# A change to a kernel

A Trainium2 kernel in Tile for eight cores. Each change is traced through the code before it is run; then its result is given, and at the end why.

## The inputs

From the reference program:

~~~python
D_MODEL = 1024
BATCH = 1
SEQ = 256
DEPTH = 2
ATTN_WIDTH = D_MODEL // 2
ATTN_HEAD_DIM = 64
ATTN_HEADS = ATTN_WIDTH // ATTN_HEAD_DIM
MOBA_BLOCK = 256
MOBA_TOPK = 3
Q_CHUNK = 128
SSD_INNER = D_MODEL // 2
SSD_HEAD_DIM = 64
SSD_HEADS = SSD_INNER // SSD_HEAD_DIM
SSD_GROUPS = 2
SSD_STATE = 128
SSD_CONV = 4
SSD_CHUNK = 256
SSD_CONV_CH = SSD_INNER + 2 * SSD_GROUPS * SSD_STATE
IN_COLS = 3 * ATTN_WIDTH + SSD_INNER + SSD_CONV_CH + SSD_HEADS
MIX_WIDTH = ATTN_WIDTH + SSD_INNER
CONF_KERNEL = 31
FFN_HIDDEN = -(-8 * D_MODEL // (3 * 256)) * 256
N_EVEN = (DEPTH + 1) // 2
N_ODD = DEPTH // 2
DN_ALPHA = (2 * DEPTH) ** 0.25
DN_BETA = (8 * DEPTH) ** -0.25
LN_EPS = 1e-5
RMS_EPS = 1e-5
kernel_name = 'moba_mamba2_conformer_deepnorm_hybrid'
_first_inputs = setup_float32
_narrow_inputs = setup_float32
~~~

The reference program's inputs, by name, type and shape, before any split over the cores:

~~~text
x: bfloat16 [1, 256, 1024]
mix_w_in: bfloat16 [1, 1024, 3080]
ssd_conv_w: bfloat16 [1, 4, 1024]
ssd_conv_b: bfloat16 [1, 1024]
ssd_dt_bias: bfloat16 [1, 8]
ssd_a_log: bfloat16 [1, 8]
ssd_d: bfloat16 [1, 8]
ssd_norm_w: bfloat16 [1, 512]
mix_w_out: bfloat16 [1, 1024, 1024]
conv_w_pw1: bfloat16 [1, 1024, 2048]
conv_b_pw1: bfloat16 [1, 2048]
conv_dw_w: bfloat16 [1, 31, 1024]
conv_dw_b: bfloat16 [1, 1024]
conv_ln_g: bfloat16 [1, 1024]
conv_ln_b: bfloat16 [1, 1024]
conv_w_pw2: bfloat16 [1, 1024, 1024]
conv_b_pw2: bfloat16 [1, 1024]
ffn_w_gate: bfloat16 [2, 1024, 2816]
ffn_w_up: bfloat16 [2, 1024, 2816]
ffn_w_down: bfloat16 [2, 2816, 1024]
ln_mix_g: bfloat16 [2, 1024]
ln_mix_b: bfloat16 [2, 1024]
ln_ffn_g: bfloat16 [2, 1024]
ln_ffn_b: bfloat16 [2, 1024]
~~~

## The kernel

This version passes the check below.

~~~python
import ml_dtypes
import numpy as np
import concourse.bass as bass
from concourse import mybir
AF = mybir.ActivationFunctionType
ALU = mybir.AluOpType
AX = mybir.AxisListType
BF = mybir.dt.bfloat16
F32 = mybir.dt.float32
ALL8 = ("core_a", "core_b", "hbm")
GROUPS = [list(range(8))]
ALPHA = 4 ** 0.25
EPS = 1e-5
NEG = -1e30
A_HI = 1.4140625
def input_shard_spec():
    return {
        "ssd_dt_bias": (None, ALL8),
        "ssd_a_log": (None, ALL8),
        "ssd_d": (None, ALL8),
        "conv_dw_w": (None, None, ALL8),
        "conv_dw_b": (None, ALL8),
        "ffn_w_gate": (None, None, ALL8),
        "ffn_w_up": (None, None, ALL8),
        "ffn_w_down": (None, ALL8, None),
    }
def _tables(nc):
    j = np.arange(256)
    slopes = np.stack([(2.0 ** (2 - h)) * j for h in range(8)]).astype(ml_dtypes.bfloat16)
    return nc.inline_tensor(slopes, name="k_slopes")
def kernel(tc, ins, outs):
    nc = tc.nc
    with tc.sbuf_pool(name="sb", bufs=1) as sb, tc.psum_pool(name="ps", bufs=1) as pp:
        with tc.manual_schedule():
            _body(tc, nc, ins, outs[0], sb, pp)
def _body(tc, nc, ins, out, sb, pp):
    pe, act, dve, pool, sp = nc.tensor, nc.scalar, nc.vector, nc.gpsimd, nc.sync
    t_slopes = _tables(nc)
    def S(name, shape, dtype=BF):
        return sb.tile(shape, dtype, name=name)
    def P(tag, shape, dtype=F32, name=None):
        return pp.tile(shape, dtype, name=name or tag, tag=tag)
    def acc(o, l, r, start=False, stop=False):
        pe.matmul(o, l, r, start=start, stop=stop, skip_group_check=True)
    w_in = ins["mix_w_in"]
    ones_m = S("ones_m", [128, 128])
    dve.memset(ones_m[:], 1.0 / 1024)
    warm_src = S("warm_src", [128, 256])
    dve.memset(warm_src[:], 0.0)
    zero_b = S("zero_b", [128, 128])
    dve.memset(zero_b[:], 0.0)
    zero_f = S("zero_f", [128, 128], F32)
    dve.memset(zero_f[:], 0.0)
    ones32 = S("ones32", [128, 128], F32)
    dve.memset(ones32[:], 1.0)
    ones_g = S("ones_g", [128, 128])
    dve.memset(ones_g[:], 1.0 / 256)
    eps_t = S("eps_t", [128, 2], F32)
    dve.memset(eps_t[:, 0:1], EPS)
    dve.memset(eps_t[:, 1:2], 1.0)
    q_aug = S("q_aug", [65, 256])
    k_aug = S("k_aug", [65, 256])
    dve.memset(q_aug[64:65, :], 0.125)
    cpad = S("cpad", [128, 259])
    dve.memset(cpad[:, 0:3], 0.0)
    hpad = S("hpad", [128, 286])
    dve.memset(hpad[:, 0:30], 0.0)
    pid_v = dve.partition_id()
    idblk = S("idblk", [128, 32])
    pwarm = P("p7", [128, 256], name="pwarm")
    def warm(n):
        for _ in range(n):
            pe.matmul(pwarm[:], ones_m[:], warm_src[:], start=True, stop=True)
    x_sb = S("x_sb", [128, 2, 1024])
    for t in range(2):
        sp.dma_start(out=x_sb[:, t, :], in_=ins["x"][0, t * 128 : (t + 1) * 128, :])
    pid = sp.partition_id()
    pid_a = act.partition_id()
    wq = S("wq", [128, 8, 5, 64])
    vd = S("vd", [128, 8, 65])
    SRC = {"q": 0, "k": 1, "v": 2, "z": 3, "xs": 4, "bc": 5}
    def load_seg(eng, p, dst, src):
        eng.dma_start(
            out=dst,
            in_=w_in[0, :, bass.ds(p * 64 + SRC[src] * 512, 64)].rearrange("(k p) c -> p k c", p=128),
        )
    act.dma_start(
        out=vd[:, :, 64:65],
        in_=w_in[0, :, bass.ds(pid_a + 3072, 1)].rearrange("(k p) c -> p k c", p=128),
    )
    load_seg(act, pid_a, wq[:, :, 0, :], "bc")
    load_seg(act, pid_a, wq[:, :, 1, :], "xs")
    act.preload_act_table_set("natural_log_exp_and_others")
    cvr = S("cvr", [5, 128])
    sp.dma_start(
        out=cvr[0:4, :].rearrange("k (a c) -> k a c", a=2),
        in_=ins["ssd_conv_w"][0].rearrange("k (a c) -> k a c", a=2)[:, :, bass.ds(pid * 64, 64)],
    )
    sp.dma_start(
        out=cvr[4:5, :].rearrange("k (a c) -> k a c", a=2),
        in_=ins["ssd_conv_b"].rearrange("k (a c) -> k a c", a=2)[:, :, bass.ds(pid * 64, 64)],
    )
    load_seg(sp, pid, wq[:, :, 2, :], "k")
    load_seg(sp, pid, wq[:, :, 3, :], "q")
    load_seg(sp, pid, wq[:, :, 4, :], "z")
    load_seg(sp, pid, vd[:, :, 0:64], "v")
    scal = S("scal", [128, 3])
    for i, nm in enumerate(("ssd_dt_bias", "ssd_a_log", "ssd_d")):
        pool.dma_start(out=scal[:, i : i + 1], in_=ins[nm][0, :].partition_broadcast(128))
    ident = S("ident", [128, 128])
    neg_a = S("neg_a", [128, 128])
    neg_s = S("neg_s", [128, 128])
    tri32 = S("tri32", [128, 128], F32)
    ident32 = S("ident32", [128, 128], F32)
    def select(dst, src, op, fill, step):
        pool.affine_select(dst[:], src[:], [[step, 128]], compare_op=op, fill=fill, base=0, channel_multiplier=-step)
    select(ident, zero_b, ALU.not_equal, 1.0, -1)
    pid_p = pool.partition_id()
    select(tri32, ones32, ALU.is_ge, 0.0, 1)
    select(ident32, zero_f, ALU.not_equal, 1.0, -1)
    select(neg_s, zero_b, ALU.is_ge, NEG, 1)
    pool.dma_start(out=k_aug[64:65, :], in_=t_slopes[bass.ds(pid_p, 1), :])
    select(neg_a, zero_b, ALU.is_ge, NEG, -1)
    for b in range(4):
        pool.tensor_copy(idblk[32 * b : 32 * b + 32, :], ident[32 * b : 32 * b + 32, 32 * b : 32 * b + 32])
    vecA = S("vecA", [40, 128])
    vecB = S("vecB", [59, 128])
    dww = S("dww", [31, 128])
    for c in (0, 64):
        sp.dma_start(out=vecA[32:40, c : c + 64], in_=ins["ssd_norm_w"][0, :].rearrange("(r p) -> r p", p=64))
    sp.dma_start(out=vecA[0:16, :], in_=ins["ln_mix_g"][:, :].rearrange("l (c p) -> (l c) p", p=128))
    sp.dma_start(out=vecA[16:32, :], in_=ins["ln_mix_b"][:, :].rearrange("l (c p) -> (l c) p", p=128))
    sp.dma_start(out=vecB[0:16, :], in_=ins["ln_ffn_g"][:, :].rearrange("l (c p) -> (l c) p", p=128))
    sp.dma_start(out=vecB[16:32, :], in_=ins["ln_ffn_b"][:, :].rearrange("l (c p) -> (l c) p", p=128))
    sp.dma_start(out=vecB[32:40, :], in_=ins["conv_ln_g"][0, :].rearrange("(c p) -> c p", p=128))
    sp.dma_start(out=vecB[40:48, :], in_=ins["conv_ln_b"][0, :].rearrange("(c p) -> c p", p=128))
    def late_vectors():
        yield sp.dma_start(out=vecB[48:56, :], in_=ins["conv_b_pw2"][0, :].rearrange("(c p) -> c p", p=128))
        yield sp.dma_start(out=vecB[56:57, :], in_=ins["conv_b_pw1"][:, bass.ds(pid * 128, 128)])
        yield sp.dma_start(out=vecB[57:58, :], in_=ins["conv_b_pw1"][:, bass.ds(pid * 128 + 1024, 128)])
        yield sp.dma_start(out=vecB[58:59, :], in_=ins["conv_dw_b"][:, :])
        yield sp.dma_start(out=dww[:], in_=ins["conv_dw_w"][0, :, :])
    wo = S("wo", [128, 8, 1024])
    wo_src = ins["mix_w_out"][0]
    wg = [S(f"wgu{l}", [128, 8, 2, 352]) for l in range(2)]
    wd = [S(f"wd{l}", [128, 3, 1024]) for l in range(2)]
    wp1 = S("wp1", [128, 8, 2, 128])
    wp2 = S("wp2", [128, 8, 1024])
    def load_wo(r0, r1):
        for half in range(2):
            yield sp.dma_start(
                out=wo[64 * half : 64 * half + 64, r0:r1, :],
                in_=wo_src[half * 512 + r0 * 64 : half * 512 + r1 * 64, :].rearrange("(r p) c -> p r c", p=64),
            )
    def load_gu(l, k0, k1):
        for i, nm in enumerate(("ffn_w_gate", "ffn_w_up")):
            yield sp.dma_start(
                out=wg[l][:, k0:k1, i, :],
                in_=ins[nm][l, k0 * 128 : k1 * 128, :].rearrange("(k p) c -> p k c", p=128),
            )
    def load_wd(l):
        yield sp.dma_start(out=wd[l][:, 0:2, :], in_=ins["ffn_w_down"][l, 0:256, :].rearrange("(m p) c -> p m c", p=128))
        yield sp.dma_start(out=wd[l][0:96, 2, :], in_=ins["ffn_w_down"][l, 256:352, :])
    def load_wp1():
        for i in range(2):
            yield sp.dma_start(
                out=wp1[:, :, i, :],
                in_=ins["conv_w_pw1"][0, :, bass.ds(pid * 128 + i * 1024, 128)].rearrange("(k p) c -> p k c", p=128),
            )
    def load_wp2(k0, k1):
        yield sp.dma_start(
            out=wp2[:, k0:k1, :],
            in_=ins["conv_w_pw2"][0, k0 * 128 : k1 * 128, :].rearrange("(k p) c -> p k c", p=128),
        )
    def after(trigger, *gens):
        for g in gens:
            for d in g:
                tc.add_manual_dep(
                    d.ins,
                    trigger.ins.name,
                    mybir.DependencyInfo(mybir.DependencyClass.Sync, mybir.DependencyReason.DATA),
                    reason="pace",
                )
    bcact = S("bcact", [128, 256])
    bcall = S("bcall", [64, 2048])
    src1 = S("src1", [128, 8, 32])
    m1 = S("m1", [128, 8, 32])
    CUTS = ((0, 2, 8), (0, 2, 4, 8), (0, 2, 8))
    xg = [
        [S(f"xg{i}{j}", [128, 8, (b - a) * 32]) for j, (a, b) in enumerate(zip(c[:-1], c[1:]))]
        for i, c in enumerate(CUTS)
    ]
    xo = [S(f"xo{i}", [128, 8, 32]) for i in range(3)]
    PIECES = ((0, 4), (4, 2), (6, 2))
    prs = [[S(f"prs{l}{h}", [128, 8, n, 32]) for h, (_, n) in enumerate(PIECES)] for l in range(2)]
    prd = [[S(f"prd{l}{h}", [128, 8, n * 32]) for h, (_, n) in enumerate(PIECES)] for l in range(2)]
    csrc = S("csrc", [128, 256])
    cdst = S("cdst", [128, 8, 32])
    fin = S("fin", [32, 1024])
    fing = [S(f"fing{h}", [32, 8, 512]) for h in range(2)]
    shared1 = [bcall, m1, *xg[0], *prd[0], *xg[1]]
    shared2 = [cdst, *xg[2], *prd[1], *fing]
    g_reg = pe.partition_id() // 4
    warm(8)
    xT = S("xT", [128, 8, 256])
    for t in range(2):
        for h in range(2):
            pt = P(f"p{2 * t + h}", [128, 4, 128], BF, name=f"xTp{t}{h}")
            for k in range(4):
                kk = h * 4 + k
                pe.transpose(pt[:, k, :], x_sb[:, t, kk * 128 : (kk + 1) * 128], ident[:])
            (act.copy if h else dve.tensor_copy)(xT[:, h * 4 : h * 4 + 4, t * 128 : (t + 1) * 128], pt[:])
    warm(3)
    cvT = S("cvT", [128, 5], F32)
    scal32 = S("scal32", [128, 3], F32)
    dve.tensor_copy(scal32[:], scal[:])
    cdiag = S("cdiag", [128, 4, 128])
    dI = S("dI", [128, 64])
    a_hi = S("a_hi", [128, 128])
    a_lo = S("a_lo", [128, 128])
    xTown = S("xTown", [128, 8, 32])
    pdt = P("p5", [128, 2], name="pdt")
    for t in range(2):
        for k in range(8):
            pe.matmul(pdt[:, t : t + 1], xT[:, k, t * 128 : (t + 1) * 128], vd[:, k, 64:65], start=k == 0, stop=k == 7)
    ptc = P("p4", [128, 5], BF, name="ptc")
    pe.transpose(ptc[0:64, :], cvr[:, 64:128], ident[0:5, 0:5])
    pe.transpose(ptc[64:128, :], cvr[:, 0:64], ident[0:5, 0:5])
    dtw = S("dtw", [128, 12], F32)
    negA = S("negA", [128, 1], F32)
    act.activation(negA[:], scal32[:, 1:2], AF.Exp)
    act.activation(dtw[:, 0:2], pdt[:], AF.Abs, bias=scal32[:, 0:1])
    act.activation(dtw[:, 2:4], dtw[:, 0:2], AF.Exp, scale=-1.0)
    act.activation(dtw[:, 4:6], dtw[:, 2:4], AF.Ln, bias=eps_t[:, 1:2])
    act.preload_act_table_set("silu_and_others")
    dve.tensor_copy(cvT[:], ptc[:])
    for k in range(2):
        dve.tensor_scalar(cdiag[:, k, :], ident[:], cvT[:, k : k + 1], None, ALU.mult)
    dve.tensor_scalar(dtw[:, 6:8], pdt[:], scal32[:, 0:1], 0.0, ALU.add, ALU.max)
    for k in range(2, 4):
        dve.tensor_scalar(cdiag[:, k, :], ident[:], cvT[:, k : k + 1], None, ALU.mult)
    dve.tensor_tensor(dtw[:, 8:10], dtw[:, 6:8], dtw[:, 4:6], ALU.add)
    dt = dtw[:, 8:10]
    nadt = S("nadt", [128, 2], F32)
    dve.tensor_scalar(nadt[:], dt, negA[:, 0:1], None, ALU.mult)
    pac = P("p4", [128, 2], name="pac")
    pbx = P("p6", [128, 256], name="pbx")
    for k in range(8):
        pe.matmul(pbx[:], wq[:, k, 0:2, :].rearrange("p a b -> p (a b)"), xT[:, k, :], start=k == 0, stop=k == 7)
    dve.tensor_copy(cpad[:, 3:259], pbx[:])
    warm(3)
    pcv = P("p0", [128, 256], name="pcv")
    for k in range(4):
        pe.matmul(pcv[:], cdiag[:, k, :], cpad[:, k : k + 256], start=k == 0, stop=k == 3)
    bc_silu = act.activation(bcact[:], pcv[:], AF.Silu, bias=cvT[:, 4:5])
    act.preload_act_table_set("exp_and_others")
    pkq = P("p1", [128, 256], name="pkq")
    for k in range(8):
        pe.matmul(pkq[:], wq[:, k, 2:4, :].rearrange("p a b -> p (a b)"), xT[:, k, :], start=k == 0, stop=k == 7)
    pe.matmul(pac[:, 0:1], tri32[:], nadt[:, 0:1], start=True, stop=True)
    pe.matmul(pac[:, 1:2], ones32[:], nadt[:, 0:1], start=True, stop=False)
    pe.matmul(pac[:, 1:2], tri32[:], nadt[:, 1:2], start=False, stop=True)
    pxs = P("p3", [128, 2, 64], BF, name="pxs")
    for t in range(2):
        pe.transpose(pxs[:, t, :], bcact[64:128, t * 128 : (t + 1) * 128], ident[64:128, 64:128])
    dve.tensor_scalar(dI[64:128, :], ident[64:128, 64:128], scal32[64:128, 2:3], None, ALU.mult)
    dve.tensor_copy(k_aug[0:64, :], pkq[0:64, :])
    dve.tensor_scalar(q_aug[0:64, :], pkq[64:128, :], 0.125, None, ALU.mult)
    acs = S("acs", [128, 2], F32)
    dve.tensor_copy(acs[:], pac[:])
    nacb = S("nacb", [128, 2, 128], F32)
    dve.tensor_scalar(nacb[:], acs[:].unsqueeze(2).to_broadcast([128, 2, 128]), -1.0, None, ALU.mult)
    pS = P("p2", [128, 384], name="pS")
    pe.matmul(pS[:, 0:128], ident[:], neg_a[:], start=True, stop=False)
    pe.matmul(pS[:, 0:128], q_aug[:, 0:128], k_aug[:, 0:128], start=False, stop=True)
    pe.matmul(pS[:, 256:384], ident[:], neg_a[:], start=True, stop=False)
    pe.matmul(pS[:, 256:384], q_aug[:, 128:256], k_aug[:, 128:256], start=False, stop=True)
    pe.matmul(pS[:, 128:256], q_aug[:, 128:256], k_aug[:, 0:128], start=True, stop=True)
    pD = P("p4", [128, 384], name="pD")
    pe.matmul(pD[:, 0:128], nacb[:, 0, :], ident32[:], start=True, stop=False)
    pe.matmul(pD[:, 0:128], ident[:], neg_s[:], start=False, stop=True)
    pe.matmul(pD[:, 128:256], nacb[:, 1, :], ident32[:], start=True, stop=True)
    pe.matmul(pD[:, 256:384], nacb[:, 1, :], ident32[:], start=True, stop=False)
    pe.matmul(pD[:, 256:384], ident[:], neg_s[:], start=False, stop=True)
    pz = P("p6", [128, 256], name="pz")
    for k in range(8):
        pe.matmul(pz[64:128, :], wq[:, k, 4, :], xT[:, k, :], start=k == 0, stop=k == 7)
    nmx = S("nmx", [128, 2], F32)
    dve.reduce_max(nmx[:, 0:1], pS[:, 0:128], axis=AX.X, negate=True)
    dve.reduce_max(nmx[:, 1:2], pS[:, 128:384], axis=AX.X, negate=True)
    xst = S("xst", [128, 2, 64])
    for t in range(2):
        dve.tensor_scalar(xst[:, t, :], pxs[:, t, :], dt[:, t : t + 1], None, ALU.mult)
    v_sb = S("v_sb", [128, 2, 64])
    pr = S("pr", [128, 384])
    sm = S("sm", [128, 2], F32)
    dec = S("dec", [128, 384])
    act.activation(pr[:, 0:128], pS[:, 0:128], AF.Exp, bias=nmx[:, 0:1], accum_out=sm[:, 0:1])
    act.activation(pr[:, 128:384], pS[:, 128:384], AF.Exp, bias=nmx[:, 1:2], accum_out=sm[:, 1:2])
    act.activation(dec[:, 0:256], pD[:, 0:256], AF.Exp, bias=acs[:, 0:1])
    act.activation(dec[:, 256:384], pD[:, 256:384], AF.Exp, bias=acs[:, 1:2])
    zt = S("zt", [128, 256])
    zh = S("zh", [128, 256])
    zs = S("zs", [128, 256])
    act.activation(zt[64:128, :], pz[64:128, :], AF.Tanh, scale=0.5)
    act.activation(zh[64:128, :], pz[64:128, :], AF.Copy, scale=0.5)
    pv = P("p5", [128, 2, 64], name="pv")
    rs = S("rs", [128, 2], F32)
    prn = S("prn", [128, 384])
    pT = P("p2", [128, 384], BF, name="pT")
    pts = S("pts", [128, 384])
    src1f = src1[:].rearrange("p s t -> p (s t)")
    def collective(shared, n):
        return tc.collective(replica_groups=GROUPS, shared_outs=[t[:] for t in shared], sems=n)
    cur = {}
    def send(dst, src, acq, **kw):
        cc = cur["cc"]
        s = cc.sems[cur["i"]]
        cur["i"] += 1
        inc = cc.remote_dma_broadcast_einops(dst, src, remote_sem=s, **kw)
        cc.wait_inc(s, inc, acquire=[acq])
        return cc.last_trigger
    def allgather(dst, src, acq):
        return send(dst, src, acq, repeat="R p f -> S p R f")
    def alltoall(dst, src, acq):
        return send(dst, src, acq, rearrange="R p S f -> S p R f")
    with collective(shared1, 10) as cc:
        cur.update(cc=cc, i=0)
        allgather(bcall[:].rearrange("p (r f) -> p r f", r=8), bcact[0:64, :], bcall[:])
        after(bc_silu, load_wo(0, 2), load_wo(2, 4), load_wo(4, 6))
        pcb = P("p0", [128, 384], name="pcb")
        for i in range(2):
            pe.matmul(
                pcb[:, 0:256],
                bcall[:, bass.ds(g_reg * 512 + i * 256, 128)],
                bcall[:, bass.ds(g_reg * 512 + 1024 + i * 256, 256)],
                start=i == 0,
                stop=i == 1,
            )
        for i in range(2):
            pe.matmul(
                pcb[:, 256:384],
                bcall[:, bass.ds(g_reg * 512 + i * 256 + 128, 128)],
                bcall[:, bass.ds(g_reg * 512 + 1024 + i * 256 + 128, 128)],
                start=i == 0,
                stop=i == 1,
            )
        for t in range(2):
            for k in range(8):
                pe.matmul(pv[:, t, :], xT[:, k, t * 128 : (t + 1) * 128], vd[:, k, 0:64], start=k == 0, stop=k == 7)
        act.copy(v_sb[:], pv[:])
        act.preload_act_table_set("natural_log_exp_and_others")
        dve.reciprocal(rs[:, 0:1], sm[:, 0:1])
        dve.reciprocal(rs[:, 1:2], sm[:, 1:2])
        dve.tensor_scalar(prn[:, 0:128], pr[:, 0:128], rs[:, 0:1], None, ALU.mult)
        pn = dve.tensor_scalar(prn[:, 128:384], pr[:, 128:384], rs[:, 1:2], None, ALU.mult)
        for i in range(3):
            pe.transpose(pT[:, i * 128 : (i + 1) * 128], prn[:, i * 128 : (i + 1) * 128], ident[:])
        G = S("G", [128, 384])
        dve.tensor_tensor(G[:, 0:256], dec[:, 0:256], pcb[:, 0:256], ALU.mult)
        dve.tensor_tensor(G[:, 256:384], dec[:, 256:384], pcb[:, 256:384], ALU.mult)
        py = P("p1", [128, 256], name="py")
        acc(py[64:128, :], dI[64:128, :], bcact[64:128, :], start=True)
        acc(py[64:128, 0:128], xst[:, 0, :], G[:, 0:128], stop=True)
        acc(py[64:128, 128:256], xst[:, 0, :], G[:, 128:256])
        acc(py[64:128, 128:256], xst[:, 1, :], G[:, 256:384], stop=True)
        dve.tensor_copy(pts[:], pT[:])
        dve.scalar_tensor_tensor(zs[64:128, :], zt[64:128, :], 1.0, zh[64:128, :], ALU.add, ALU.mult)
        dve.tensor_tensor(src1f[64:128, :], py[64:128, :], zs[64:128, :], ALU.mult)
        pO = P("p3", [64, 256], name="pO")
        pe.matmul(pO[:, 0:128], v_sb[:, 0, :], pts[:, 0:128], start=True, stop=True)
        pe.matmul(pO[:, 128:256], v_sb[:, 0, :], pts[:, 128:256], start=True, stop=False)
        pe.matmul(pO[:, 128:256], v_sb[:, 1, :], pts[:, 256:384], start=False, stop=True)
        dve.tensor_copy(src1f[0:64, :], pO[:])
        alltoall(m1[:], src1[:], m1[:])
        after(pn, load_wo(6, 8), load_gu(0, 0, 4))
        vTa = S("vTa", [128, 40])
        pta = P("p4", [128, 40], BF, name="pta")
        pe.transpose(pta[:], vecA[:], ident[0:40, 0:40])
        warm(6)
        dve.tensor_copy(vTa[:], pta[:])
        def expand(eng, nm, ap):
            t = S(nm, [128, 8, 32])
            (eng.tensor_copy if eng is dve else eng.copy)(t[:], ap.unsqueeze(2).to_broadcast([128, 8, 32]))
            return t
        nwx = expand(dve, "nwx", vTa[:, 32:40])
        dve.tensor_scalar(a_hi[:], ident[:], A_HI, None, ALU.mult)
        dve.tensor_scalar(a_lo[:], ident[:], ALPHA - A_HI, None, ALU.mult)
        dve.tensor_copy(xTown[:], xT[:, :, bass.ds(pid_v * 32, 32)])
        def residual(parts, xres):
            for ap, c0, n in parts:
                acc(ap, a_hi[:], xres[:, c0 : c0 + n, :], start=True)
                acc(ap, a_lo[:], xres[:, c0 : c0 + n, :])
        def two_banks(t0, t1, nm):
            return [(P(t, [128, 4, 32], name=f"{nm}{i}")[:], 4 * i, 4) for i, t in enumerate((t0, t1))]
        sq = S("sq", [128, 8, 32])
        act.activation(sq[64:128], m1[64:128], AF.Square)
        mw = S("mw", [128, 8, 32])
        dve.tensor_tensor(mw[64:128], m1[64:128], nwx[64:128], ALU.mult)
        pms = P("p5", [128, 2, 32], name="pms")
        po = two_banks("p6", "p0", "po1")
        residual(po, xTown)
        for r in range(8):
            pe.matmul(
                pms[:, r // 4, :], ones_g[64:128, :], sq[64:128, r, :],
                start=r % 4 == 0, stop=r % 4 == 3,
            )
        warm(4)
        lnt = S("lnt", [128, 2, 32], F32)
        rst = S("rst", [128, 2, 32])
        act.activation(lnt[64:128], pms[64:128], AF.Ln, bias=eps_t[64:128, 0:1])
        act.activation(rst[64:128], lnt[64:128], AF.Exp, scale=-0.5)
        ga = expand(dve, "ga", vTa[:, 0:8])
        rmsd = dve.tensor_tensor(
            m1[64:128].rearrange("p (g r) t -> p g r t", g=2),
            mw[64:128].rearrange("p (g r) t -> p g r t", g=2),
            rst[64:128].unsqueeze(2).to_broadcast([64, 2, 4, 32]),
            ALU.mult,
        )
        ba = expand(dve, "ba", vTa[:, 16:24])
        def linear_tok(parts, w, rhs):
            def mm(r, c):
                ap, c0, _ = parts[c // 4]
                acc(ap[:, c - c0, :], w[:, r, c * 128 : (c + 1) * 128], rhs[:, r, :], stop=r == 7)
            for r in range(4):
                for c in range(8):
                    mm(r, c)
            for h in range(2):
                for r in range(4, 8):
                    for c in range(4 * h, 4 * h + 4):
                        mm(r, c)
        def bc_t(ap, n):
            return ap.unsqueeze(1).to_broadcast([128, n, 32])
        def layer_norm(nm, parts, gx, bx, dst, tags, warms, after_exp=None, cuts=(0, 4, 8), on_piece=None):
            s2 = S(f"s2{nm}", [128, 8, 32])
            pm = P(tags[0], [128, 32], name=f"pm{nm}")
            pq = P(tags[1], [128, 32], name=f"pq{nm}")
            if nm == "c":
                ub = parts
                act.activation(s2[:], ub[:], AF.Square)
                spans = [(0, 8)]
            else:
                ub = S(f"ub{nm}", [128, 8, 32])
                spans = [(c0, n) for _, c0, n in parts]
            for i, (c0, n) in enumerate(spans):
                if nm != "c":
                    dve.tensor_copy(ub[:, c0 : c0 + n, :], parts[i][0])
                    act.activation(s2[:, c0 : c0 + n, :], parts[i][0], AF.Square)
            for i, (c0, n) in enumerate(spans):
                for k in range(c0, c0 + n):
                    acc(pm[:], ones_m[:], ub[:, k, :], start=k == 0, stop=k == 7)
                for k in range(c0, c0 + n):
                    acc(pq[:], ones_m[:], s2[:, k, :], start=k == 0, stop=k == 7)
            warm(warms)
            mb = S(f"mb{nm}", [128, 32])
            ms = S(f"ms{nm}", [128, 32], F32)
            vr = S(f"vr{nm}", [128, 32], F32)
            rstd = S(f"rstd{nm}", [128, 32])
            v = S(f"v{nm}", [128, 8, 32])
            act.activation(ms[:], pm[:], AF.Square)
            act.copy(mb[:], pm[:])
            dve.tensor_tensor(vr[:], pq[:], ms[:], ALU.subtract)
            dve.tensor_tensor(v[:, 0:4], ub[:, 0:4], bc_t(mb[:], 4), ALU.subtract)
            dve.tensor_scalar(vr[:], vr[:], 0.0, EPS, ALU.max, ALU.add)
            dve.tensor_tensor(v[:, 4:8], ub[:, 4:8], bc_t(mb[:], 4), ALU.subtract)
            act.activation(vr[:], vr[:], AF.Ln)
            act.activation(rstd[:], vr[:], AF.Exp, scale=-0.5)
            if after_exp:
                act.preload_act_table_set(after_exp)
            dve.tensor_tensor(v[:], v[:], gx[:], ALU.mult)
            last = []
            pieces = list(zip(cuts[:-1], cuts[1:]))
            def scale(a, b):
                dve.tensor_tensor(v[:, a:b], v[:, a:b], bc_t(rstd[:], b - a), ALU.mult)
            scale(*pieces[0])
            for i, (a, b) in enumerate(pieces):
                if i + 1 < len(pieces):
                    scale(*pieces[i + 1])
                last.append(dve.tensor_tensor(dst[:, a:b], v[:, a:b], bx[:, a:b], ALU.add))
                if on_piece:
                    on_piece(i, a, b)
            return last
        def gather(i):
            def piece(j, a, b):
                t = xg[i][j]
                allgather(t[:], xo[i][:, a:b, :].rearrange("p c t -> p (c t)"), t[:])
            return piece
        def gathered(i):
            def chunk(k):
                j = max(j for j, a in enumerate(CUTS[i][:-1]) if a <= k)
                n = CUTS[i][j + 1] - CUTS[i][j]
                return xg[i][j][:].rearrange("p r (c t) -> p r c t", c=n)[:, :, k - CUTS[i][j], :]
            return chunk
        after(rmsd, load_gu(0, 4, 8))
        linear_tok(po, wo, m1)
        done = layer_norm(
            "a", po, ga, ba, xo[0], ("p1", "p2"), 12, after_exp="silu_and_others", cuts=CUTS[0], on_piece=gather(0)
        )
        after(done[0], late_vectors(), load_wd(0), load_wp1())
        warm(8)
        vTb = S("vTb", [128, 59])
        vT = S("vT", [128, 3], F32)
        dwT = S("dwT", [128, 31])
        dblk = S("dblk", [128, 31, 32])
        ex = {}
        def prep_vectors():
            ptv = P("p0", [128, 59], BF, name="ptv")
            pe.transpose(ptv[:], vecB[:], ident[0:59, 0:59])
            ptd = P("p6", [128, 31], BF, name="ptd")
            pe.transpose(ptd[:], dww[:], ident[0:31, 0:31])
            dve.tensor_copy(vTb[:], ptv[:])
            dve.tensor_copy(vT[:], ptv[:, 56:59])
            dve.tensor_copy(dwT[:], ptd[:])
        def prep_expand(group):
            for eng, nm, ap in group:
                ex[nm] = expand(eng, nm, ap)
        def ffn(l, xk, xown, nm, extra):
            pgu = [P(f"p{3 + m}", [128, 2, 256], name=f"pgu{nm}{m}") for m in range(3)]
            h = S(f"h{nm}", [128, 3, 256])
            sg = S(f"sg{nm}", [128, 3, 256])
            MM = (128, 128, 96)
            def gu(m, i, k):
                acc(
                    pgu[m][0 : MM[m], i, :], wg[l][:, k, i, m * 128 : m * 128 + MM[m]], xk(k),
                    start=k == 0 and i == 0, stop=k == 7,
                )
            for m in range(3):
                for i in range(2):
                    for k in range(2):
                        gu(m, i, k)
            if extra:
                prep_vectors()
                prep_expand(((dve, "gb", vTb[:, 0:8]), (dve, "bb", vTb[:, 16:24]), (act, "gc", vTb[:, 32:40])))
            for m in range(3):
                for i in range(2):
                    for k in range(2, 8):
                        gu(m, i, k)
                mm = MM[m]
                act.activation(sg[0:mm, m, :], pgu[m][0:mm, 0, :], AF.Silu)
                dve.tensor_tensor(h[0:mm, m, :], sg[0:mm, m, :], pgu[m][0:mm, 1, :], ALU.mult)
                if extra and m == 0:
                    prep_expand(((act, "bc", vTb[:, 40:48]), (dve, "pb", vTb[:, 48:56])))
                if extra and m == 1:
                    prep_expand(((act, "gd", vTa[:, 8:16]), (dve, "bd", vTa[:, 24:32])))
            act.preload_act_table_set("natural_log_exp_and_others")
            pd = {}
            for tag, cs in (("p6", (0, 1)), ("p0", (2, 3)), ("p3", (4,)), ("p4", (5,)), ("p5", (6,)), ("p6", (7,))):
                t = P(tag, [128, len(cs), 8, 32], name=f"pd{nm}{cs[0]}")
                for j, c in enumerate(cs):
                    pd[c] = (t, j)
            def down(c, m):
                t, j = pd[c]
                acc(
                    t[:, j, :, :], wd[l][0 : MM[m], m, c * 128 : (c + 1) * 128], h[0 : MM[m], m, :],
                    start=m == 0 and j == 0, stop=m == 2,
                )
            def evac(c, eng):
                t, _ = pd[c]
                p = 0 if c < 4 else 1 if c < 6 else 2
                c0 = c - PIECES[p][0]
                n = 2 if c < 4 else 1
                f = act.copy if eng is act else dve.tensor_copy
                return f(prs[l][p][:, :, c0 : c0 + n, :].rearrange("p s c t -> p c s t"), t[:])
            def ship(p):
                alltoall(prd[l][p][:], prs[l][p][:].rearrange("p s c t -> p s (c t)"), prd[l][p][:])
            for c in range(4):
                for m in range(2):
                    down(c, m)
            pout = [(P("p1", [128, 4, 32], name=f"pout{nm}0")[:], 0, 4), (P("p2", [128, 2, 32], name=f"pout{nm}1")[:], 4, 2)]
            for c in range(4):
                down(c, 2)
            evac(0, dve)
            evac(2, act)
            ship(0)
            for c in (4, 5):
                for m in range(3):
                    down(c, m)
            evac(4, dve)
            evac(5, act)
            ship(1)
            for c in (6, 7):
                for m in range(3):
                    down(c, m)
            last = evac(6, dve)
            evac(7, act)
            ship(2)
            pout.append((P("p0", [128, 2, 32], name=f"pout{nm}2")[:], 6, 2))
            residual(pout, xown)
            warm(3)
            for p, (ap, c0, n) in enumerate(pout):
                for r in range(8):
                    acc(ap.rearrange("p c t -> p (c t)"), ident[:], prd[l][p][:, r, :], stop=r == 7)
            return pout, last
        po, trig = ffn(0, gathered(0), xo[0], "f", True)
        after(trig, load_wp2(0, 2), load_wp2(2, 4))
        done = layer_norm(
            "b", po, ex["gb"], ex["bb"], xo[1], ("p3", "p4"), 12, after_exp="sigmoid_and_others", cuts=CUTS[1], on_piece=gather(1)
        )
        after(done[-1], load_wp2(4, 6), load_wp2(6, 8), load_gu(1, 0, 4))
        dve.tensor_tensor(
            dblk[:],
            idblk[:].unsqueeze(1).to_broadcast([128, 31, 32]),
            dwT[:].unsqueeze(2).to_broadcast([128, 31, 32]),
            ALU.mult,
        )
        prep_expand(((dve, "ge", vTb[:, 8:16]), (dve, "be", vTb[:, 24:32])))
        warm(8)
        xk = gathered(1)
        pvg = [P(f"p{5 + i}", [128, 256], name=f"pvg{i}") for i in range(2)]
        for k0, k1 in ((0, 2), (2, 4), (4, 8)):
            for i in (1, 0):
                for k in range(k0, k1):
                    acc(pvg[i][:], wp1[:, k, i, :], xk(k), start=k == 0, stop=k == 7)
    with collective(shared2, 8) as cc:
        cur.update(cc=cc, i=0)
        sgm = S("sgm", [128, 256])
        act.activation(sgm[:], pvg[1][:], AF.Sigmoid, bias=vT[:, 1:2])
        act.preload_act_table_set("natural_log_exp_and_others")
        dve.scalar_tensor_tensor(hpad[:, 30:286], pvg[0][:], vT[:, 0:1], sgm[:], ALU.add, ALU.mult)
        warm(4)
        pb = [P(f"p{b}", [128, 256], name=f"pb{b}") for b in range(4)]
        for t in range(8):
            for b in range(4):
                for d in range(4):
                    tap = 4 * t + d
                    if tap < 31:
                        pe.matmul(
                            pb[b][32 * d : 32 * d + 32, :], dblk[32 * b : 32 * b + 32, tap, :],
                            hpad[32 * b : 32 * b + 32, tap : tap + 256],
                            start=t == 0, stop=tap + 4 >= 31, skip_group_check=True, tile_position=(32 * b, 32 * d),
                        )
        pbs = S("pbs", [128, 4, 256])
        for b in range(4):
            (act.copy if b % 2 else dve.tensor_copy)(pbs[:, b, :], pb[b][:])
        pdw = P("p4", [128, 256], name="pdw")
        warm(2)
        for b in range(4):
            pe.matmul(
                pdw[32 * b : 32 * b + 32, :], idblk[:], pbs[:, b, :],
                start=True, stop=True, skip_group_check=True, tile_position=(0, 32 * b),
            )
        cs = act.activation(csrc[:], pdw[:], AF.Identity, bias=vT[:, 2:3])
        alltoall(cdst[:], csrc[:].rearrange("p (s t) -> p s t", s=8), cdst[:])
        after(cs, load_gu(1, 4, 8), load_wd(1))
        po = two_banks("p5", "p6", "po2")
        residual(po, xo[1])
        for ap, c0, n in po:
            acc(ap, ident[:], ex["pb"][:, c0 : c0 + n, :])
        warm(8)
        hn = S("hn", [128, 8, 32])
        hs = S("hs", [128, 8, 32])
        def silu_half(i, a, b):
            act.activation(hs[:, a:b], hn[:, a:b], AF.Silu)
        layer_norm("c", cdst, ex["gc"], ex["bc"], hn, ("p0", "p1"), 10, after_exp="silu_and_others", on_piece=silu_half)
        act.preload_act_table_set("natural_log_exp_and_others")
        linear_tok(po, wp2, hs)
        layer_norm(
            "d", po, ex["gd"], ex["bd"], xo[2], ("p2", "p3"), 12, after_exp="silu_and_others", cuts=CUTS[2], on_piece=gather(2)
        )
        warm(8)
        po, trig = ffn(1, gathered(2), xo[2], "g", False)
        x4 = S("x4", [128, 8, 32])
        pf = [P(t, [32, 4, 128], BF, name=f"pf{i}") for i, t in enumerate(("p5", "p6"))]
        layer_norm("e", po, ex["ge"], ex["be"], x4, ("p3", "p4"), 12)
        for i in range(2):
            for c in range(4):
                pe.transpose(pf[i][:, c, :], x4[:, 4 * i + c, :], ident[:])
            (act.copy if i else dve.tensor_copy)(
                fin[:, i * 512 : i * 512 + 512], pf[i][:].rearrange("p c f -> p (c f)")
            )
            allgather(fing[i][:], fin[:, i * 512 : i * 512 + 512], fing[i][:])
    for i in range(2):
        sp.dma_start(
            out=out[0, :, i * 512 : (i + 1) * 512].rearrange("(r t) c -> t r c", r=8), in_=fing[i][:]
        )
~~~

## The check

Each version is built for the chip and then run in the instruction-level simulator with its race detector on. The run must end, and the outputs must be finite and agree with the reference within bounds. A version can fail by a data race, a semaphore race, a deadlock, NaN or inf, wrong values, a read of memory that it has not written, or a refusal by the build. The simulator fills memory that was never written with NaN and refuses most reads of bytes that still belong to an earlier tile. Tile gives a tile its slot at its first write; tiles of one tag take their slots in the order in which the code first writes them, while other ready work may be reordered; a deadlock over slots is found when the kernel is built. The race detector takes semaphore waits and drains, with what follows from them, as order. Queue order serves between TensorE's matmuls and transposes, except in the row-tile case below; on another engine it does not order a compute instruction's write after an earlier compute instruction's read, whatever the distance. It also counts as data races, when nothing orders them, two engines on one PSUM bank and 32-partition quadrant, reads included; two matmuls from different row tiles of one tiling mode into one bank and quadrant; and two Pool instructions in which different Q7 cores both read or both write the same 16 partitions, the cores being counted from each operand's start partition. A wait on an engine's compute instruction covers its earlier compute instructions. Most reads of SBUF or PSUM bytes last written under another tensor's name are refused, padding included.

## Change 1, to the kernel above

~~~diff
--- before.py
+++ after.py
@@ -263,7 +263,7 @@
     pxs = P("p3", [128, 2, 64], BF, name="pxs")
     for t in range(2):
         pe.transpose(pxs[:, t, :], bcact[64:128, t * 128 : (t + 1) * 128], ident[64:128, 64:128])
-    dve.tensor_scalar(dI[64:128, :], ident[64:128, 64:128], scal32[64:128, 2:3], None, ALU.mult)
+    dve.tensor_scalar(dI[64:128, :], ident[64:128, 64:128], scal32[64:128, 2:3], 0.5, ALU.mult, ALU.mult)
     dve.tensor_copy(k_aug[0:64, :], pkq[0:64, :])
     dve.tensor_scalar(q_aug[0:64, :], pkq[64:128, :], 0.125, None, ALU.mult)
     acs = S("acs", [128, 2], F32)
@@ -276,6 +276,7 @@
     pe.matmul(pS[:, 256:384], ident[:], neg_a[:], start=True, stop=False)
     pe.matmul(pS[:, 256:384], q_aug[:, 128:256], k_aug[:, 128:256], start=False, stop=True)
     pe.matmul(pS[:, 128:256], q_aug[:, 128:256], k_aug[:, 0:128], start=True, stop=True)
+    pv = P("p5", [128, 2, 64], name="pv")
     pD = P("p4", [128, 384], name="pD")
     pe.matmul(pD[:, 0:128], nacb[:, 0, :], ident32[:], start=True, stop=False)
     pe.matmul(pD[:, 0:128], ident[:], neg_s[:], start=False, stop=True)
@@ -283,14 +284,12 @@
     pe.matmul(pD[:, 256:384], nacb[:, 1, :], ident32[:], start=True, stop=False)
     pe.matmul(pD[:, 256:384], ident[:], neg_s[:], start=False, stop=True)
     pz = P("p6", [128, 256], name="pz")
-    for k in range(8):
-        pe.matmul(pz[64:128, :], wq[:, k, 4, :], xT[:, k, :], start=k == 0, stop=k == 7)
     nmx = S("nmx", [128, 2], F32)
     dve.reduce_max(nmx[:, 0:1], pS[:, 0:128], axis=AX.X, negate=True)
     dve.reduce_max(nmx[:, 1:2], pS[:, 128:384], axis=AX.X, negate=True)
     xst = S("xst", [128, 2, 64])
     for t in range(2):
-        dve.tensor_scalar(xst[:, t, :], pxs[:, t, :], dt[:, t : t + 1], None, ALU.mult)
+        dve.tensor_scalar(xst[:, t, :], pxs[:, t, :], dt[:, t : t + 1], 0.5, ALU.mult, ALU.mult)
     v_sb = S("v_sb", [128, 2, 64])
     pr = S("pr", [128, 384])
     sm = S("sm", [128, 2], F32)
@@ -300,11 +299,7 @@
     act.activation(dec[:, 0:256], pD[:, 0:256], AF.Exp, bias=acs[:, 0:1])
     act.activation(dec[:, 256:384], pD[:, 256:384], AF.Exp, bias=acs[:, 1:2])
     zt = S("zt", [128, 256])
-    zh = S("zh", [128, 256])
     zs = S("zs", [128, 256])
-    act.activation(zt[64:128, :], pz[64:128, :], AF.Tanh, scale=0.5)
-    act.activation(zh[64:128, :], pz[64:128, :], AF.Copy, scale=0.5)
-    pv = P("p5", [128, 2, 64], name="pv")
     rs = S("rs", [128, 2], F32)
     prn = S("prn", [128, 384])
     pT = P("p2", [128, 384], BF, name="pT")
@@ -345,17 +340,19 @@
                 start=i == 0,
                 stop=i == 1,
             )
+        for k in range(8):
+            pe.matmul(pz[64:128, :], wq[:, k, 4, :], xT[:, k, :], start=k == 0, stop=k == 7)
+        act.activation(zt[64:128, :], pz[64:128, :], AF.Tanh, scale=0.5)
+        act.copy(v_sb[:], pv[:])
+        dve.reciprocal(rs[:, 0:1], sm[:, 0:1])
+        dve.reciprocal(rs[:, 1:2], sm[:, 1:2])
+        dve.tensor_scalar(prn[:, 0:128], pr[:, 0:128], rs[:, 0:1], None, ALU.mult)
+        dve.tensor_scalar(prn[:, 128:384], pr[:, 128:384], rs[:, 1:2], None, ALU.mult)
+        for i in range(3):
+            pe.transpose(pT[:, i * 128 : (i + 1) * 128], prn[:, i * 128 : (i + 1) * 128], ident[:])
         for t in range(2):
             for k in range(8):
                 pe.matmul(pv[:, t, :], xT[:, k, t * 128 : (t + 1) * 128], vd[:, k, 0:64], start=k == 0, stop=k == 7)
-        act.copy(v_sb[:], pv[:])
-        act.preload_act_table_set("natural_log_exp_and_others")
-        dve.reciprocal(rs[:, 0:1], sm[:, 0:1])
-        dve.reciprocal(rs[:, 1:2], sm[:, 1:2])
-        dve.tensor_scalar(prn[:, 0:128], pr[:, 0:128], rs[:, 0:1], None, ALU.mult)
-        pn = dve.tensor_scalar(prn[:, 128:384], pr[:, 128:384], rs[:, 1:2], None, ALU.mult)
-        for i in range(3):
-            pe.transpose(pT[:, i * 128 : (i + 1) * 128], prn[:, i * 128 : (i + 1) * 128], ident[:])
         G = S("G", [128, 384])
         dve.tensor_tensor(G[:, 0:256], dec[:, 0:256], pcb[:, 0:256], ALU.mult)
         dve.tensor_tensor(G[:, 256:384], dec[:, 256:384], pcb[:, 256:384], ALU.mult)
@@ -365,19 +362,20 @@
         acc(py[64:128, 128:256], xst[:, 0, :], G[:, 128:256])
         acc(py[64:128, 128:256], xst[:, 1, :], G[:, 256:384], stop=True)
         dve.tensor_copy(pts[:], pT[:])
-        dve.scalar_tensor_tensor(zs[64:128, :], zt[64:128, :], 1.0, zh[64:128, :], ALU.add, ALU.mult)
+        zs_i = dve.scalar_tensor_tensor(zs[64:128, :], zt[64:128, :], 1.0, pz[64:128, :], ALU.add, ALU.mult)
         dve.tensor_tensor(src1f[64:128, :], py[64:128, :], zs[64:128, :], ALU.mult)
         pO = P("p3", [64, 256], name="pO")
         pe.matmul(pO[:, 0:128], v_sb[:, 0, :], pts[:, 0:128], start=True, stop=True)
         pe.matmul(pO[:, 128:256], v_sb[:, 0, :], pts[:, 128:256], start=True, stop=False)
         pe.matmul(pO[:, 128:256], v_sb[:, 1, :], pts[:, 256:384], start=False, stop=True)
-        dve.tensor_copy(src1f[0:64, :], pO[:])
+        act.copy(src1f[0:64, :], pO[:])
+        act.preload_act_table_set("natural_log_exp_and_others")
         alltoall(m1[:], src1[:], m1[:])
-        after(pn, load_wo(6, 8), load_gu(0, 0, 4))
+        after(zs_i, load_wo(6, 8), load_gu(0, 0, 4), load_gu(0, 4, 8))
         vTa = S("vTa", [128, 40])
         pta = P("p4", [128, 40], BF, name="pta")
         pe.transpose(pta[:], vecA[:], ident[0:40, 0:40])
-        warm(6)
+        warm(10)
         dve.tensor_copy(vTa[:], pta[:])
         def expand(eng, nm, ap):
             t = S(nm, [128, 8, 32])
@@ -396,28 +394,53 @@
         sq = S("sq", [128, 8, 32])
         act.activation(sq[64:128], m1[64:128], AF.Square)
         mw = S("mw", [128, 8, 32])
-        dve.tensor_tensor(mw[64:128], m1[64:128], nwx[64:128], ALU.mult)
+        for r in (0, 4):
+            dve.tensor_tensor(mw[64:128, r : r + 4], m1[64:128, r : r + 4], nwx[64:128, r : r + 4], ALU.mult)
+        ga = expand(dve, "ga", vTa[:, 0:8])
+        ba = expand(dve, "ba", vTa[:, 16:24])
         pms = P("p5", [128, 2, 32], name="pms")
         po = two_banks("p6", "p0", "po1")
         residual(po, xTown)
-        for r in range(8):
-            pe.matmul(
-                pms[:, r // 4, :], ones_g[64:128, :], sq[64:128, r, :],
-                start=r % 4 == 0, stop=r % 4 == 3,
-            )
-        warm(4)
+        py0 = P("p1", [128, 8, 32], name="py0")
+        py1 = [P(t, [128, 4, 32], name=f"py1{t}") for t in ("p2", "p3")]
+        order = [(r, c) for r in range(4) for c in range(8)]
+        order += [(r, c) for h in range(2) for r in range(4, 8) for c in range(4 * h, 4 * h + 4)]
+        def attn_part(r, c):
+            ap, c0, _ = po[c // 4]
+            acc(ap[:, c - c0, :], wo[0:64, r, c * 128 : (c + 1) * 128], m1[0:64, r, :])
+        def y_part(r, c):
+            dst = py0[:, c, :] if r < 4 else py1[c // 4][:, c % 4, :]
+            acc(
+                dst, wo[64:128, r, c * 128 : (c + 1) * 128], mw[64:128, r, :],
+                start=r % 4 == 0 and c == (0 if r < 4 else c // 4 * 4), stop=r % 4 == 3,
+            )
+        for i in range(64 + 8):
+            if i < 64:
+                attn_part(*order[i])
+            if i >= 8:
+                y_part(*order[i - 8])
+            if i == 20:
+                for r in range(8):
+                    pe.matmul(
+                        pms[:, r // 4, :], ones_g[64:128, :], sq[64:128, r, :],
+                        start=r % 4 == 0, stop=r % 4 == 3,
+                    )
         lnt = S("lnt", [128, 2, 32], F32)
         rst = S("rst", [128, 2, 32])
-        act.activation(lnt[64:128], pms[64:128], AF.Ln, bias=eps_t[64:128, 0:1])
-        act.activation(rst[64:128], lnt[64:128], AF.Exp, scale=-0.5)
-        ga = expand(dve, "ga", vTa[:, 0:8])
-        rmsd = dve.tensor_tensor(
-            m1[64:128].rearrange("p (g r) t -> p g r t", g=2),
-            mw[64:128].rearrange("p (g r) t -> p g r t", g=2),
-            rst[64:128].unsqueeze(2).to_broadcast([64, 2, 4, 32]),
-            ALU.mult,
-        )
-        ba = expand(dve, "ba", vTa[:, 16:24])
+        act.activation(lnt[:], pms[:], AF.Ln, bias=eps_t[:, 0:1])
+        act.activation(rst[:], lnt[:], AF.Exp, scale=-0.5)
+        t0 = S("t0", [128, 8, 32])
+        t1 = S("t1", [128, 8, 32])
+        def bc_t(ap, n):
+            return ap.unsqueeze(1).to_broadcast([128, n, 32])
+        y0_i = dve.tensor_tensor(t0[:], py0[:], bc_t(rst[:, 0, :], 8), ALU.mult)
+        after(y0_i, late_vectors())
+        for h in range(2):
+            dve.tensor_tensor(t1[:, 4 * h : 4 * h + 4], py1[h][:], bc_t(rst[:, 1, :], 4), ALU.mult)
+        for h, (ap, c0, n) in enumerate(po):
+            acc(ap, ident[:], t0[:, c0 : c0 + n, :])
+        for h, (ap, c0, n) in enumerate(po):
+            acc(ap, ident[:], t1[:, c0 : c0 + n, :], stop=True)
         def linear_tok(parts, w, rhs):
             def mm(r, c):
                 ap, c0, _ = parts[c // 4]
@@ -429,8 +452,6 @@
                 for r in range(4, 8):
                     for c in range(4 * h, 4 * h + 4):
                         mm(r, c)
-        def bc_t(ap, n):
-            return ap.unsqueeze(1).to_broadcast([128, n, 32])
         def layer_norm(nm, parts, gx, bx, dst, tags, warms, after_exp=None, cuts=(0, 4, 8), on_piece=None):
             s2 = S(f"s2{nm}", [128, 8, 32])
             pm = P(tags[0], [128, 32], name=f"pm{nm}")
@@ -491,12 +512,10 @@
                 n = CUTS[i][j + 1] - CUTS[i][j]
                 return xg[i][j][:].rearrange("p r (c t) -> p r c t", c=n)[:, :, k - CUTS[i][j], :]
             return chunk
-        after(rmsd, load_gu(0, 4, 8))
-        linear_tok(po, wo, m1)
         done = layer_norm(
-            "a", po, ga, ba, xo[0], ("p1", "p2"), 12, after_exp="silu_and_others", cuts=CUTS[0], on_piece=gather(0)
+            "a", po, ga, ba, xo[0], ("p4", "p1"), 12, after_exp="silu_and_others", cuts=CUTS[0], on_piece=gather(0)
         )
-        after(done[0], late_vectors(), load_wd(0), load_wp1())
+        after(done[0], load_wd(0), load_wp1())
         warm(8)
         vTb = S("vTb", [128, 59])
         vT = S("vT", [128, 3], F32)
@@ -528,9 +547,6 @@
                 for i in range(2):
                     for k in range(2):
                         gu(m, i, k)
-            if extra:
-                prep_vectors()
-                prep_expand(((dve, "gb", vTb[:, 0:8]), (dve, "bb", vTb[:, 16:24]), (act, "gc", vTb[:, 32:40])))
             for m in range(3):
                 for i in range(2):
                     for k in range(2, 8):
@@ -539,6 +555,8 @@
                 act.activation(sg[0:mm, m, :], pgu[m][0:mm, 0, :], AF.Silu)
                 dve.tensor_tensor(h[0:mm, m, :], sg[0:mm, m, :], pgu[m][0:mm, 1, :], ALU.mult)
                 if extra and m == 0:
+                    prep_vectors()
+                    prep_expand(((dve, "gb", vTb[:, 0:8]), (dve, "bb", vTb[:, 16:24]), (act, "gc", vTb[:, 32:40])))
                     prep_expand(((act, "bc", vTb[:, 40:48]), (dve, "pb", vTb[:, 48:56])))
                 if extra and m == 1:
                     prep_expand(((act, "gd", vTa[:, 8:16]), (dve, "bd", vTa[:, 24:32])))
~~~

### Trace

1. Hunks in order.
   - `dI` and `xst` each gain a second `0.5, ALU.mult`.
   - `pv = P("p5", ...)` moves up, before `pD`.
   - The eight `pz` matmuls (p6) leave the pre-collective region; `zh` and its activation vanish; the Tanh leaves with them.
   - Inside the first collective: `pz` matmuls, Tanh, `act.copy(v_sb[:], pv[:])`, reciprocals, `prn`, `pT` transposes, then the `pv` matmul loop.
   - `zs` now reads `pz` on DVE; `pO` is evacuated by ACT; one table preload moves; the pacing trigger becomes `zs_i`, and `load_gu(0, 4, 8)` joins it.
   - `warm(6)` becomes `warm(10)`.
   - The mix projection splits into `attn_part` (rows 0:64, p6/p0) and `y_part` (rows 64:128, new `py0` p1, `py1` p2/p3), with `t0`, `t1` scaled and added through `ident`.
   - `bc_t` moves up; the `linear_tok(po, wo, m1)` call goes; layer norm "a" uses tags p4, p1; `late_vectors` is triggered by `y0_i`.
   - `prep_vectors` and one expand group move to `m == 0` in `ffn`.

2. Factors of one half. Before, `zh = 0.5*pz` and `zs = (tanh+1)*zh`. Now `zs = (zt+1)*pz`, twice as large. `py` is the sum of the `dI` term and the two `xst` terms, and both operands carry 0.5, so `py` halves. The product is unchanged. Are any uses of `xst` or `dI` elsewhere? Only the `acc(py...)` lines use them. Closed.

3. `zs` operands: `zt` is SBUF, `pz` PSUM; one PSUM tensor input on VectorE is allowed by the Trainium skill's PSUM page. Both start at partition 64. `py` times `zs` has one PSUM input as well. Tag p6 goes `pbx`, `pz`, `po1` bank 0; `pz` is read by Tanh and `zs`, both ahead of `residual(po, xTown)`. Closed.

4. The block inside the collective, in written order:
   - `pe.matmul(pz[64:128, :], ...)`, k = 0..7;
   - `act.activation(zt[64:128, :], pz[64:128, :], AF.Tanh, scale=0.5)`;
   - `act.copy(v_sb[:], pv[:])`;
   - reciprocals, two `prn` scalings, three transposes into `pT`;
   - `for t ... for k ... pe.matmul(pv[:, t, :], ...)`, sixteen matmuls.
   
   In the earlier version the sixteen matmuls came first and the copy followed them. Here the copy is traced before t=0, k=0. Who has written `pv` by then?

5. Every mention of `pv`: the `P("p5", [128, 2, 64], name="pv")` call, the copy, the matmul loop. The tile call writes nothing. The hunk moving the tile call up adds no matmul at its new place. The old loop is a context line in the diff, so it exists once, after the copy. The names `pvg` and `pb` are other tiles. No write precedes the copy.

6. Could dependency tracking reverse the two? Tile draws read-after-write edges from accesses already traced. At the copy the history of `pv` holds no write, so no edge from the matmuls to the copy exists; instead the later matmuls become writes after that read. The copy therefore stands ahead of the writers on every schedule.

7. What lies in the p5 bytes? The earlier p5 tile is `pdt` [128, 2], written by sixteen matmuls and read by the Abs activation and the `dtw[:, 6:8]` tensor_scalar. It covers 2 fp32 columns, 8 bytes per partition; `pv` covers 128 fp32 columns, 512 bytes. Because a slot goes to a tile at its first write, at the copy p5 either still belongs to `pdt` or was never handed to `pv`. Columns 0..1 would be `pdt`'s values under another name; columns 2..127 of this p5 slot were written by nobody. Either reading is a read of unwritten bytes or of an earlier tile's bytes. Were the simulator to let it through, NaN would enter `v_sb`, then `pO` and `src1`.

8. `pO` evacuation by ACT: `act.copy(src1f[0:64, :], pO[:])` writes partitions 0:64, DVE writes 64:128; SBUF halves are disjoint. Legal. The table preload follows it; Tanh runs under `exp_and_others`, set by an earlier preload. Closed.

9. Split projection. `order` has 32 + 32 = 64 entries; the loop runs i = 0..71.
   - i = 0: `attn_part(0,0)` only, into p6.
   - i = 8: `attn_part(1,0)` and `y_part(0,0)`, start True, clearing p1.
   - i = 40: `order[32]` = (4,0) into `py1[0]` with start True (c == 0), clearing p2. `order[48]` = (4,4) starts p3 at i = 56.
   - i = 71: `y_part(7,7)`, stop True.
   
   Other columns meet clear bits and overwrite, as the skill's PSUM page states for a start on only the first matmul in a bank. Row tile 0 writes only p6 and p0; row tile 64 writes only p1, p2, p3 and `pms` on p5. Do two row tiles meet in one bank? No. Closed.

10. `pms` output now spans 128 partitions from `ones_g[64:128, :]`, so `lnt[:]` and `rst[:]` over 128 read written bytes; `sq` and `mw` are written on 64:128 before use. `pms[:, 0]` starts at r = 0 and clears its bank; `pms[:, 1]` starts at r = 4, clearing bits but leaving the finished group's data. `t0`, `t1` take one PSUM input each. Closed.

11. Tags: `pm` "a" on p4 follows `pta`, read by `vTa`; `pq` on p1 follows `py0`, read by `t0`. `prep_vectors` on p0, p6 follows `po`, read in layer norm "a"; p6 and p0 are then reused by `pd`. `vTb` is written before the expand group in the same branch; `dwT` and `vT` before the convolution. `late_vectors` is issued before `prep_vectors` is traced. Closed.

12. Weighing: the one finding is `act.copy(v_sb[:], pv[:])` ahead of the only writes of `pv`, certain on every schedule. The first failure is forecast as a refused read of p5 bytes that `pv` has not written. A build that balks over the slotless tile, or NaN further on, would be later or rarer forms of the same fault.

Verdict before the run: it reads memory that it has not written, or goes out of bounds (chance of passing: 3 in 100).

### Result

The version read memory that it had not written, or went out of bounds.

~~~text
concourse.bass_interp.WorkerFailure: Worker process crashed during simulation: 1 (exit code 1), 3 (exit code 1), 4 (exit code 1), 5 (exit code 1), 6 (exit code 1), 7 (exit code 1), 8 (exit code 1)
Worker 1 raised RuntimeError: Attempt to read data for psum tensor pv_357 (id: 14) accessed memory that's potentially conflicting with
- pdt_272 (line 42, id: 6)
(The other workers' errors are in this exception's `raised`, and on stderr.)
~~~

## Trying a fix

Steps 4 to 7 found it: psum tensor pv_357 (id: 14) is `pv` read by `act.copy(v_sb[:], pv[:])`, and pdt_272 (line 42, id: 6) is the earlier p5 tile `pdt`. The copy has to follow all sixteen `pv` matmuls and precede `pO`.

~~~diff
--- before.py
+++ after.py
@@ -344,5 +344,4 @@
             pe.matmul(pz[64:128, :], wq[:, k, 4, :], xT[:, k, :], start=k == 0, stop=k == 7)
         act.activation(zt[64:128, :], pz[64:128, :], AF.Tanh, scale=0.5)
-        act.copy(v_sb[:], pv[:])
         dve.reciprocal(rs[:, 0:1], sm[:, 0:1])
         dve.reciprocal(rs[:, 1:2], sm[:, 1:2])
@@ -354,4 +353,5 @@
             for k in range(8):
                 pe.matmul(pv[:, t, :], xT[:, k, t * 128 : (t + 1) * 128], vd[:, k, 0:64], start=k == 0, stop=k == 7)
+        act.copy(v_sb[:], pv[:])
         G = S("G", [128, 384])
         dve.tensor_tensor(G[:, 0:256], dec[:, 0:256], pcb[:, 0:256], ALU.mult)
~~~

The copy now reads 128 columns that sixteen matmuls have written, and `pO` reads `v_sb` after it. The p5 order becomes `pdt`, `pv`, `pms`, each read before the next write. No tile is added, so the space total stays. The remaining risk is a hidden fault in the split projection, whose 64 + 64 matmuls use row tiles on separate banks; none shows on recount. Chance of passing: 88 in 100.

The patched version passed the check.

The pass confirms that, with the copy below the loop, the check finds no further fault, the split projection included; the patched version was not run on a chip. The patch cures the fault and keeps the change's later place for the `pv` matmuls; it gives up only the copy's place ahead of the reciprocals. Moving the matmul loop above the copy would also serve, but would take back that later place.

## Why change 1 failed

The rule that decides is that most reads of bytes last written under another tensor's name are refused; it comes from the check's text. A tile call writes nothing and the slot is given at the first write, so only the written order protects such a read. Before change 1 the copy stood directly below the matmul loop, and that order protected it.

A chip would be harmed as well (not run): `v_sb` would take whatever p5 held before the V matmuls and feed `pO`. By the skill's PSUM page, PSUM data is not reset within a process, so stale values would give a wrong attention output without an error.

The trace in hindsight. Steps 4 to 7 decided it. The result settles step 7's doubt in favour of the earlier-tile reading.

Step 9 holds for the 64-row matmuls that it speaks of, where it says "Row tile 0 writes only p6 and p0; row tile 64 writes only p1, p2, p3 and `pms` on p5". It leaves out `residual(po, xTown)`, which writes p6 and p0 with `a_hi[:]` and `a_lo[:]` over all 128 rows, as do the later `ident[:]` matmuls with `t0` and `t1`. Those belong to neither 64-row tile, and the check counts only different row tiles of one tiling mode. Among `attn_part`, `y_part` and the `pms` matmuls the two 64-row halves share no bank. The patched version keeps those lines, so its pass bears on the simulator's view only. Step 10's "now spans" is wrong if read as a change: the `pms` matmuls wrote all 128 partitions before as well, and only `lnt` and `rst` were widened to them.

To carry over. When a change reorders a block that holds both a tile's writers and its reader, check that all the writes under that tile's name that cover the bytes read still stand before the read, because the tile call itself writes nothing and its slot may still hold an earlier tile of the same tag.
